# A change to a kernel

A Trainium2 kernel in Tile. Each change is traced through the code before it is run; then its result is given, and at the end why.

## The inputs

From the reference program:

~~~python
D_MODEL = 2048
BATCH = 1
SEQ = 512
DEPTH = 1
PLE_DIM = 256
A_HEADS = 16
A_KV_GROUPS = 4
A_REP = A_HEADS // A_KV_GROUPS
HEAD_DIM = 64
A_WIDTH = A_HEADS * HEAD_DIM
A_KV_WIDTH = A_KV_GROUPS * HEAD_DIM
CMP_LEN = 32
CMP_STRIDE = 16
CMP_RATIO = CMP_LEN // CMP_STRIDE
SEL_BLOCK = 64
SEL_TOP_N = 16
WINDOW = 512
Q_BLOCK = 128
FORCE_BONUS = 1000.0
B_WIDTH = D_MODEL // 2
B_GROUPS = 8
B_GROUP_DIM = B_WIDTH // B_GROUPS
B_CHUNK = 128
N_BRANCHES = 2
NEG = -1e30
EPS = 1e-6
IN_SPLITS = [A_WIDTH,
             6 * A_KV_WIDTH,
             3 * A_HEADS,
             A_WIDTH,
             2 * B_WIDTH,
             B_WIDTH,
             N_BRANCHES * D_MODEL]
IN_WIDTH = int(sum(IN_SPLITS))
SPLIT_IDX = [int(c) for c in np.cumsum(IN_SPLITS)[:-1]]
kernel_name = "hybrid_nsa_gmlp_gated_block"
_drawn_inputs = setup_inputs
def setup_inputs(seed: int = 0) -> dict:
    key = jax.random.key(seed)
    ks = jax.random.split(key, 24)
    f32 = jnp.float32
    nrm = lambda k, shape, sc: jax.random.normal(k, shape, f32) * sc
    L = DEPTH
    return {
        "x": nrm(ks[0], (BATCH, SEQ, D_MODEL), 1.0),
        "p": nrm(ks[1], (DEPTH, BATCH, SEQ, PLE_DIM), 1.0),
        "norm_g": 1.0 + nrm(ks[2], (L, D_MODEL), 0.05),
        "w_in": nrm(ks[3], (L, D_MODEL, IN_WIDTH), D_MODEL ** -0.5),
        "cmp_pe_k": nrm(ks[4], (L, CMP_LEN, HEAD_DIM), 0.1),
        "cmp_w1_k": nrm(ks[5], (L, CMP_LEN, HEAD_DIM, HEAD_DIM), (CMP_LEN * HEAD_DIM) ** -0.5),
        "cmp_w2_k": nrm(ks[6], (L, HEAD_DIM, HEAD_DIM), HEAD_DIM ** -0.5),
        "cmp_pe_v": nrm(ks[7], (L, CMP_LEN, HEAD_DIM), 0.1),
        "cmp_w1_v": nrm(ks[8], (L, CMP_LEN, HEAD_DIM, HEAD_DIM), (CMP_LEN * HEAD_DIM) ** -0.5),
        "cmp_w2_v": nrm(ks[9], (L, HEAD_DIM, HEAD_DIM), HEAD_DIM ** -0.5),
        "ln_v_g": 1.0 + nrm(ks[10], (L, B_WIDTH), 0.05),
        "ln_v_b": nrm(ks[11], (L, B_WIDTH), 0.02),
        "sgu_w": nrm(ks[12], (L, B_GROUPS, B_CHUNK, B_CHUNK), B_CHUNK ** -0.5),
        "sgu_b": 1.0 + nrm(ks[13], (L, B_GROUPS, B_CHUNK), 0.05),
        "w_up_a": nrm(ks[14], (L, A_WIDTH, D_MODEL), A_WIDTH ** -0.5),
        "w_up_b": nrm(ks[15], (L, B_WIDTH, D_MODEL), B_WIDTH ** -0.5),
        "w_out": nrm(ks[16], (L, D_MODEL, D_MODEL), D_MODEL ** -0.5),
        "w_ple": nrm(ks[17], (L, PLE_DIM, D_MODEL), PLE_DIM ** -0.5),
        "w_ple_gate": nrm(ks[18], (L, D_MODEL, D_MODEL), D_MODEL ** -0.5),
        "final_g": 1.0 + nrm(ks[19], (D_MODEL,), 0.05),
    }
def setup_inputs(seed=0):
    import zlib
    import numpy as np
    out = dict(_drawn_inputs(seed))
    spreads = {}
    factors = {'norm_g': 2.693,
     'cmp_pe_k': 8.0,
     'cmp_w1_k': 4.451,
     'cmp_w2_k': 4.421,
     'cmp_pe_v': 21.044,
     'ln_v_g': 8.0,
     'ln_v_b': 33.621,
     'sgu_b': 6.026}
    for name, (base, spread) in spreads.items():
        noise = np.random.default_rng([zlib.crc32(name.encode()), seed]).standard_normal(out[name].shape)
        drawn = base * np.exp(spread * noise) if base else spread * noise
        out[name] = __import__('jax').numpy.asarray(drawn.astype(out[name].dtype))
    for name, factor in factors.items():
        out[name] = (out[name] * factor).astype(out[name].dtype)
    return out
~~~

## The kernel

This version passes the check below.

~~~python
import math
from collections import deque
from contextlib import ExitStack
import numpy as np
import concourse.bass as bass
import concourse.tile as tile
from concourse import mybir
from concourse._compat import with_exitstack
from concourse.masks import make_identity
F32 = mybir.dt.float32
F32R = mybir.dt.float32r
BF16 = mybir.dt.bfloat16
AF = mybir.ActivationFunctionType
ALU = mybir.AluOpType
AX = mybir.AxisListType
PSUM = bass.MemoryType.PSUM
P = 128
S = 512
D = 2048
TT = S // P
KT = D // P
HEADS = 16
GROUPS = 4
HD = 64
NCMP = 32
EPS = 1e-6
MASKED = -3.0e32
C_Q, C_KV, C_G, C_ZA, C_UV, C_ZB, C_M = 0, 1024, 2560, 2608, 3632, 5680, 6704
SLOPE = [float(v) for v in np.power(
    np.float32(2.0), -8.0 * np.arange(1, HEADS + 1, dtype=np.float32) / HEADS).astype(np.float32)]
class Job:
    def __init__(self, name, kind, w, c0, cols, kt, act, evac, banks=None):
        self.name, self.kind, self.w, self.c0, self.cols, self.kt = name, kind, w, c0, cols, kt
        self.act, self.evac, self.banks = act, evac, banks
        self.per_sub = max(1, 512 // cols)
        self.per_load = 2 * self.per_sub
@with_exitstack
def kernel_body(ctx: ExitStack, tc: tile.TileContext, x, p, norm_g, w_in,
                      pe_k, w1_k, w2_k, pe_v, w1_v, w2_v, ln_g, ln_b, sgu_w, sgu_b,
                      w_up_a, w_up_b, w_out, w_ple, w_ple_gate, final_g, out):
    nc = tc.nc
    x, out = x[0], out[0]
    p = p[0, 0]
    norm_g, w_in, ln_g, ln_b, sgu_w, sgu_b = norm_g[0], w_in[0], ln_g[0], ln_b[0], sgu_w[0], sgu_b[0]
    pe_k, w1_k, w2_k, pe_v, w1_v, w2_v = pe_k[0], w1_k[0], w2_k[0], pe_v[0], w1_v[0], w2_v[0]
    w_up_a, w_up_b, w_out, w_ple, w_ple_gate = w_up_a[0], w_up_b[0], w_out[0], w_ple[0], w_ple_gate[0]
    ctx.enter_context(tc.manual_schedule())
    const = ctx.enter_context(tc.tile_pool(name="const", bufs=1))
    stream = ctx.enter_context(tc.tile_pool(name="stream", bufs=3))
    acts = ctx.enter_context(tc.tile_pool(name="acts", bufs=1))
    psum = ctx.enter_context(tc.tile_pool(name="psum", bufs=2, space=PSUM))
    def bank(kind, name):
        return psum.tile([P, 512], F32, tag=kind, name=name)
    ident = const.tile([P, P], F32, name="ident")
    make_identity(nc, ident)
    eps_t = const.tile([P, 1], F32, name="eps_t")
    nc.gpsimd.memset(eps_t, EPS)
    ph_act = ExitStack()
    actp = ph_act.enter_context(tc.tile_pool(name="actp", bufs=1, side="right"))
    act_h = actp.tile([P, KT, S], F32R, name="act_h")
    act_l = actp.tile([P, KT, S], F32R, name="act_l")
    ob_h = acts.tile([P, 8, S], F32R, name="ob_h")
    ob_l = acts.tile([P, 8, S], F32R, name="ob_l")
    def split(hi, lo, src, scale=None):
        if scale is None:
            nc.scalar.copy(hi, src)
            nc.vector.tensor_tensor(out=lo, in0=src, in1=hi.bitcast(F32), op=ALU.subtract)
        else:
            nc.scalar.mul(hi, src, scale)
            nc.vector.scalar_tensor_tensor(out=lo, in0=src, scalar=scale, in1=hi.bitcast(F32),
                                           op0=ALU.mult, op1=ALU.subtract)
    jobs, subs, loads = [], [], []
    background = deque()
    def add_job(job):
        first = 0
        while first < job.kt:
            n = min(job.per_load, job.kt - first)
            loads.append((job, first, n))
            for k in range(first, first + n, job.per_sub):
                subs.append((job, k, min(job.per_sub, first + n - k), len(loads) - 1))
            first += n
        jobs.append(job)
    raw, parts = {}, {}
    state = {"loads": 0, "subs": 0}
    def load_to(i):
        while state["loads"] <= min(i, len(loads) - 1):
            job, k0, n = loads[state["loads"]]
            t = stream.tile([P, n, job.cols], F32, tag="raw", name="raw")
            nc.sync.dma_start(t, job.w[k0 * P:(k0 + n) * P, job.c0:job.c0 + job.cols]
                              .rearrange("(k p) c -> p k c", p=P))
            raw[state["loads"]] = (t, k0)
            state["loads"] += 1
    def split_to(i):
        while state["subs"] <= min(i, len(subs) - 1):
            job, k, n, li = subs[state["subs"]]
            load_to(li + 2)
            t, k0 = raw[li]
            hi = stream.tile([P, n, job.cols], F32R, tag="hi", name="hi")
            lo = stream.tile([P, n, job.cols], F32R, tag="lo", name="lo")
            split(hi, lo, t[:, k - k0:k - k0 + n])
            parts[state["subs"]] = (hi, lo)
            state["subs"] += 1
    done = set()
    def gemm():
        si = 0
        for job in jobs:
            if job.kind == "T":
                ps = bank("g", "ps_" + job.name)
            else:
                ps = [bank(b, f"ps_{job.name}{t}") for t, b in enumerate(job.banks)]
            k = 0
            while k < job.kt:
                split_to(si + 2)
                for _ in range(2):
                    if background:
                        background.popleft()()
                n = subs[si][2]
                hi, lo = parts.pop(si)
                for j in range(n):
                    ah, al = job.act(k)
                    st, sp = k == 0, k == job.kt - 1
                    if job.kind == "T":
                        nc.tensor.matmul(ps, hi[:, j], ah, start=st, stop=False)
                        nc.tensor.matmul(ps, hi[:, j], al, start=False, stop=False)
                        nc.tensor.matmul(ps, lo[:, j], ah, start=False, stop=sp)
                        yield
                    else:
                        for t in range(TT):
                            o, sl = ps[t][:, :job.cols], slice(t * P, t * P + P)
                            nc.tensor.matmul(o, ah[:, sl], hi[:, j], start=st, stop=False)
                            nc.tensor.matmul(o, ah[:, sl], lo[:, j], start=False, stop=False)
                            nc.tensor.matmul(o, al[:, sl], hi[:, j], start=False, stop=sp)
                            if t < TT - 1:
                                yield
                        if not sp:
                            yield
                    k += 1
                si += 1
            job.evac(ps)
            done.add(job.name)
            yield
    run = None
    def fill(n):
        for _ in range(n):
            if next(run, None) is None and False:
                return
    def finish(name):
        while name not in done:
            next(run)
    ph_ab = ExitStack()
    mid = ph_ab.enter_context(tc.tile_pool(name="mid", bufs=1))
    ph_o = ExitStack()
    o32 = None
    def h_act(k):
        return act_h[:, k], act_l[:, k]
    vt = mid.tile([P, 2, TT, GROUPS, 2 * HD], F32R, name="vt")
    gates = mid.tile([P, TT, 48], F32, name="gates")
    kc_h = mid.tile([P, GROUPS, NCMP], F32R, name="kc_h")
    kc_l = mid.tile([P, GROUPS, NCMP], F32R, name="kc_l")
    vc = mid.tile([P, GROUPS, HD], F32, name="vc")
    def kk(b, g):
        return g * 2 + b
    def evac_k(b, a):
        def f(ps):
            g0, g1 = kk(b, 2 * a), kk(b, 2 * a + 1)
            lo_r, up_r = slice(0, 64), slice(64, 128)
            for dst, srow, g in ((lo_r, lo_r, g0), (up_r, up_r, g1), (up_r, lo_r, g0), (lo_r, up_r, g1)):
                nc.scalar.copy(ob_h[dst, g], ps[srow])
            for dst, srow, g in ((lo_r, lo_r, g0), (up_r, up_r, g1), (up_r, lo_r, g0), (lo_r, up_r, g1)):
                nc.vector.tensor_tensor(out=ob_l[dst, g], in0=ps[srow], in1=ob_h[srow, g].bitcast(F32),
                                        op=ALU.subtract)
        return f
    def evac_v(b):
        def f(ps):
            for t in range(TT):
                src = ps[t][:, :256].rearrange("p (g d) -> p g d", g=GROUPS)
                split(vt[:, b, t, :, 0:HD], vt[:, b, t, :, HD:], src)
                if b == 1:
                    nc.scalar.activation(gates[:, t], ps[t][:, 256:304], AF.Tanh, scale=0.5)
                    nc.vector.tensor_scalar(out=gates[:, t], in0=gates[:, t], scalar1=1.0, scalar2=0.5,
                                            op0=ALU.add, op1=ALU.mult)
        return f
    qs = {}
    def evac_q(ft):
        def f(ps):
            for hh in range(2):
                h = 2 * ft + hh
                sc = 0.125 / SLOPE[h]
                q = mid.tile([P, S], F32R, tag="qs", name=f"qs{h}", bufs=6)
                a = slice(64 * hh, 64 * hh + 64)
                b = slice(64 - 64 * hh, 128 - 64 * hh)
                nc.scalar.mul(q[a], ps[a], sc)
                nc.vector.scalar_tensor_tensor(out=q[b], in0=ps[a], scalar=sc, in1=q[a].bitcast(F32),
                                               op0=ALU.mult, op1=ALU.subtract)
                qs[h] = q
        return f
    half_done = set()
    tmp_pool = {}
    def put_o(ft, sl, t):
        if (ft, sl.start) in half_done:
            nc.vector.tensor_tensor(out=o32[:, ft, sl], in0=o32[:, ft, sl], in1=t, op=ALU.mult)
        else:
            nc.vector.tensor_copy(o32[:, ft, sl], t)
            half_done.add((ft, sl.start))
    def evac_za(ft):
        def f(ps):
            t = tmp_pool["p"].tile([P, S], F32, tag="zt", name="zt", bufs=tmp_pool["n"])
            nc.scalar.activation(t, ps, AF.Tanh, scale=0.5)
            for sl in (slice(256, 512), slice(0, 256)):
                if (ft, sl.start) in half_done:
                    nc.vector.scalar_tensor_tensor(out=t[:, sl], in0=t[:, sl], scalar=1.0, in1=ps[:, sl],
                                                   op0=ALU.add, op1=ALU.mult)
                    put_o(ft, sl, t[:, sl])
                else:
                    nc.vector.scalar_tensor_tensor(out=o32[:, ft, sl], in0=t[:, sl], scalar=1.0, in1=ps[:, sl],
                                                   op0=ALU.add, op1=ALU.mult)
                    half_done.add((ft, sl.start))
        return f
    xs, ys = ("g", "g", "s", "s"), ("t", "t", "o", "o")
    vs_b, vw_b = ("t", "t", "s", "s"), ("o", "o", "t", "t")
    tok = {}
    def evac_c(which, a):
        def f(ps):
            t = tok[which]
            g0, g1 = 2 * a, 2 * a + 1
            nc.scalar.copy(t[0:64, g0, 1:513], ps[0:64])
            nc.vector.tensor_copy(t[64:128, g1, 0:512], ps[64:128])
            nc.scalar.copy(t[64:128, g0, 0:512], ps[0:64])
            nc.vector.tensor_copy(t[0:64, g1, 1:513], ps[64:128])
        return f
    for a in range(2):
        add_job(Job(f"kc{a}", "T", w_in, C_KV + 128 * a, 128, KT, h_act, evac_c("k", a)))
    for a in range(2):
        add_job(Job(f"vc{a}", "T", w_in, C_KV + 256 + 128 * a, 128, KT, h_act, evac_c("v", a)))
    for b, c in ((0, 512), (1, 1024)):
        for a in range(2):
            add_job(Job(f"k{b}{a}", "T", w_in, C_KV + c + 128 * a, 128, KT, h_act, evac_k(b, a)))
    add_job(Job("vs", "N", w_in, C_KV + 768, 256, KT, h_act, evac_v(0), vs_b))
    add_job(Job("vw", "N", w_in, C_KV + 1280, 304, KT, h_act, evac_v(1), vw_b))
    def q_job(ft):
        add_job(Job(f"q{ft}", "T", w_in, C_Q + 128 * ft, 128, KT, h_act, evac_q(ft)))
    def z_job(ft):
        add_job(Job(f"za{ft}", "T", w_in, C_ZA + 128 * ft, 128, KT, h_act, evac_za(ft)))
    for s in "q0 q1 z0 q2 q3 z1 z2 q4 q5 z3 q6 q7 z4 z5 z6 z7".split():
        (q_job if s[0] == "q" else z_job)(int(s[1]))
    phase_b_units = 16 * 14
    c_tiles = {}
    def evac_vn(c):
        def f(ps):
            vn, st = c_tiles["vn"], c_tiles["st"]
            for t in range(TT):
                nc.scalar.activation(vn[:, t, 512 * c:512 * c + 512], ps[t], AF.Gelu_apprx_tanh)
                nc.vector.bn_stats(st[:, t, c], vn[:, t, 512 * c:512 * c + 512])
        return f
    def evac_u(ft):
        def f(ps):
            nc.scalar.activation(c_tiles["uz"][:, ft], ps, AF.Gelu_apprx_tanh)
        return f
    def evac_zb(ft):
        def f(ps):
            uz = c_tiles["uz"]
            t = tmp_pool["p"].tile([P, S], F32, tag="zt", name="zt", bufs=tmp_pool["n"])
            nc.scalar.activation(t, ps, AF.Tanh, scale=0.5)
            nc.vector.scalar_tensor_tensor(out=t, in0=t, scalar=1.0, in1=ps, op0=ALU.add, op1=ALU.mult)
            nc.vector.tensor_tensor(out=t, in0=t, in1=uz[:, ft], op=ALU.mult)
            split(ob_h[:, ft], ob_l[:, ft], t, 0.5)
        return f
    for c in range(2):
        add_job(Job(f"vn{c}", "N", w_in, C_UV + 1024 + 512 * c, 512, KT, h_act, evac_vn(c), (vs_b, vw_b)[c]))
    for ft in range(8):
        add_job(Job(f"u{ft}", "T", w_in, C_UV + 128 * ft, 128, KT, h_act, evac_u(ft)))
    for ft in range(8):
        add_job(Job(f"zb{ft}", "T", w_in, C_ZB + 128 * ft, 128, KT, h_act, evac_zb(ft)))
    oa = {}
    def oa_act(k):
        return oa["h"][:, k], oa["l"][:, k]
    def ob_act(k):
        return ob_h[:, k], ob_l[:, k]
    merge_tiles = {}
    def evac_gate(f, n):
        def e(ps):
            t = tmp_pool["p"].tile([P, S], F32, tag=f"sig{n}", name=f"sig{n}")
            nc.scalar.activation(t, ps, AF.Tanh, scale=0.5)
            merge_tiles[n] = t
            if f == KT - 1 and n == 1:
                for i in range(KT - 1):
                    background.append(merged_split(i))
        return e
    split_done = set()
    def merged_split(f):
        def e():
            split(act_h[:, f], act_l[:, f], merge_tiles["m"][:, f], 0.5)
            split_done.add(f)
            if len(split_done) == KT:
                for tt in range(TT):
                    nc.gpsimd.dma_start(x2[:, tt], x[tt * P:tt * P + P])
        return e
    def evac_up(f, n):
        def e(ps):
            t = merge_tiles[n]
            nc.vector.scalar_tensor_tensor(out=t, in0=t, scalar=1.0, in1=ps, op0=ALU.add, op1=ALU.mult)
            if n == 1:
                nc.gpsimd.tensor_tensor(out=merge_tiles["m"][:, f], in0=merge_tiles[0], in1=t, op=ALU.add)
                if f == KT - 1:
                    background.append(merged_split(f))
        return e
    for f in range(KT):
        add_job(Job(f"ma{f}", "T", w_in, C_M + 128 * f, 128, KT, h_act, evac_gate(f, 0)))
        add_job(Job(f"mb{f}", "T", w_in, C_M + D + 128 * f, 128, KT, h_act, evac_gate(f, 1)))
        add_job(Job(f"ua{f}", "T", w_up_a, 128 * f, 128, 8, oa_act, evac_up(f, 0)))
        add_job(Job(f"ub{f}", "T", w_up_b, 128 * f, 128, 8, ob_act, evac_up(f, 1)))
    def merged_act(k):
        while k not in split_done:
            background.popleft()()
        return act_h[:, k], act_l[:, k]
    def evac_out(cg):
        def e(ps):
            while len(split_done) < KT:
                background.popleft()()
            for t in range(TT):
                sl = x2[:, t, 512 * cg:512 * cg + 512]
                nc.vector.tensor_tensor(out=sl, in0=sl, in1=ps[t], op=ALU.add)
        return e
    add_job(Job("pl0", "N", w_ple, 0, 512, 2, lambda k: p_act(k), lambda ps: evac_ple(0)(ps), ys))
    for cg in range(4):
        add_job(Job(f"wo{cg}", "N", w_out, 512 * cg, 512, KT, merged_act, evac_out(cg), (xs, ys)[cg % 2]))
    def x2_act(k):
        return (oa["h"], oa["l"])[0][:, k] if k < 8 else ob_h[:, k - 8], \
            oa["l"][:, k] if k < 8 else ob_l[:, k - 8]
    f_tiles = {}
    def p_act(k):
        return f_tiles["ph"][:, k], f_tiles["pl"][:, k]
    def evac_ple(cg):
        def e(ps):
            t = f_tiles["pool"].tile([P, TT, 512], F32, tag="ple", name="ple")
            for i in range(TT):
                nc.scalar.copy(t[:, i], ps[i])
            f_tiles["ple"] = t
        return e
    def evac_ple_gate(cg):
        def e(ps):
            sg = [f_tiles["pool"].tile([P, 512], F32, tag="sg", name="sg", bufs=4) for _ in range(TT)]
            for t in range(TT):
                nc.scalar.activation(sg[t], ps[t], AF.Tanh, scale=0.5)
            for t in range(TT):
                nc.vector.scalar_tensor_tensor(out=sg[t], in0=sg[t], scalar=1.0, in1=f_tiles["ple"][:, t],
                                               op0=ALU.add, op1=ALU.mult)
                sl = x2[:, t, 512 * cg:512 * cg + 512]
                nc.vector.scalar_tensor_tensor(out=sl, in0=sg[t], scalar=0.5, in1=sl, op0=ALU.mult, op1=ALU.add)
                background.append(lambda t=t, sl=sl: nc.scalar.activation(
                    sg[t], sl, AF.Square, accum_out=f_tiles["ss"][:, t, cg:cg + 1]))
        return e
    for cg in range(4):
        if cg:
            add_job(Job(f"pl{cg}", "N", w_ple, 512 * cg, 512, 2, p_act, evac_ple(cg), ys))
        add_job(Job(f"pg{cg}", "N", w_ple_gate, 512 * cg, 512, KT, x2_act, evac_ple_gate(cg), xs))
    run = gemm()
    with tc.tile_pool(name="xin", bufs=4, side="right") as xin:
        xt = [xin.tile([P, D], F32, tag="xt", name=f"xt{t}") for t in range(TT)]
        gb = xin.tile([P, D], F32, name="gb", bufs=1)
        nc.sync.dma_start(xt[0], x[0:P])
        nc.sync.dma_start(gb, bass.AP(tensor=norm_g.tensor, offset=norm_g.offset, ap=[[0, P], [1, D]]))
        for t in range(1, TT):
            nc.sync.dma_start(xt[t], x[t * P:t * P + P])
        load_to(1)
        def normalise(t):
            sq = xin.tile([P, D], BF16, tag="sq", name="sq", bufs=1)
            st = xin.tile([P, 2], F32, tag="st", name="st")
            nc.scalar.activation(sq, xt[t], AF.Square, accum_out=st[:, 0:1])
            nc.scalar.activation(st[:, 1:2], st[:, 0:1], AF.Sqrt, bias=eps_t, scale=1.0 / D)
            nc.vector.reciprocal(st[:, 0:1], st[:, 1:2])
            nc.vector.scalar_tensor_tensor(out=xt[t], in0=xt[t], scalar=st[:, 0:1], in1=gb,
                                           op0=ALU.mult, op1=ALU.mult)
        normalise(0)
        for t in range(TT):
            if t + 1 < TT:
                normalise(t + 1)
            else:
                split_to(1)
            for kg in range(4):
                b = bank("st"[kg % 2], "ps_x")
                for j in range(4):
                    k = 4 * kg + j
                    nc.tensor.transpose(b[:, j * P:j * P + P], xt[t][:, k * P:k * P + P], ident)
                bv = b.rearrange("p (k t) -> p k t", k=4)
                split(act_h[:, 4 * kg:4 * kg + 4, t * P:t * P + P], act_l[:, 4 * kg:4 * kg + 4, t * P:t * P + P], bv)
    orow = ph_o.enter_context(tc.tile_pool(name="orow", bufs=1, side="right"))
    o32 = orow.tile([P, 8, S], F32, name="o32")
    b0 = mid.tile([P, S], F32, name="b0")
    c0 = mid.tile([P, TT, NCMP], F32, name="c0")
    cm = mid.tile([P, NCMP], F32, name="cm")
    nc.gpsimd.iota(b0, pattern=[[1, S]], base=-384, channel_multiplier=-1, allow_small_or_imprecise_dtypes=True)
    nc.gpsimd.affine_select(out=b0, in_=b0, pattern=[[-1, S]], compare_op=ALU.is_ge, fill=MASKED,
                            base=384, channel_multiplier=1)
    nc.gpsimd.iota(c0, pattern=[[-P, TT], [16, NCMP]], base=31, channel_multiplier=-1,
                   allow_small_or_imprecise_dtypes=True)
    nc.gpsimd.affine_select(out=c0, in_=c0, pattern=[[P, TT], [-16, NCMP]], compare_op=ALU.is_ge, fill=MASKED,
                            base=-31, channel_multiplier=1)
    nc.gpsimd.memset(cm, 1.0)
    nc.gpsimd.affine_select(out=cm, in_=cm, pattern=[[-16, NCMP]], compare_op=ALU.is_ge, fill=0.0,
                            base=-31, channel_multiplier=1)
    with tc.tile_pool(name="cmp", bufs=1) as cmp:
        w1t, w2t, pet = {}, {}, {}
        for n, w1, w2, pe in (("k", w1_k, w2_k, pe_k), ("v", w1_v, w2_v, pe_v)):
            w1t[n] = cmp.tile([P, 16, HD], F32, name="w1" + n)
            nc.sync.dma_start(w1t[n], w1.rearrange("l d e -> (l d) e").rearrange("(m p) e -> p m e", p=P))
            w2t[n] = cmp.tile([HD, 2, HD], F32, name="w2" + n)
            pet[n] = cmp.tile([NCMP, 2, HD], F32, name="pe" + n)
            for i in range(2):
                nc.sync.dma_start(w2t[n][:, i], w2)
                nc.sync.dma_start(pet[n][:, i], pe)
            tok[n] = cmp.tile([P, GROUPS, 546], F32, name="tok" + n)
            nc.gpsimd.memset(tok[n][:, :, 512:546], 0.0)
            nc.gpsimd.memset(tok[n][:, :, 0:1], 0.0)
        for n in "kv":
            b = bank("t", "ps_pe")
            nc.tensor.transpose(b[:, :NCMP], pet[n].rearrange("l i d -> l (i d)"), ident[:NCMP, :NCMP])
            nc.vector.tensor_copy(tok[n][0:64, 0, 513:545], b[0:64, :NCMP])
            nc.vector.tensor_copy(tok[n][64:128, 0, 512:544], b[64:128, :NCMP])
        finish("vc1")
        hid = {}
        def hidden(n):
            b = bank("o", "ps_hid")
            o = b[:HD, :132].rearrange("p (g n) -> p g n", g=GROUPS)
            for m in range(16):
                nc.tensor.matmul(o, w1t[n][:, m], tok[n][:, :, 1 + 2 * m:2 + 2 * m + 512:16],
                                 start=m == 0, stop=m == 15)
                if m % 4 == 3:
                    fill(1)
            c = cmp.tile([HD, 1], F32, name="c" + n)
            nc.vector.tensor_copy(c, b[:HD, 32:33])
            y = cmp.tile([HD, GROUPS, NCMP], F32, name="y" + n)
            nc.vector.tensor_scalar(out=y, in0=o[:, :, :NCMP], scalar1=c, scalar2=None, op0=ALU.add)
            t = cmp.tile([HD, GROUPS, NCMP], F32, name="t" + n)
            nc.scalar.activation(t, y, AF.Tanh, scale=0.5)
            nc.vector.scalar_tensor_tensor(out=y, in0=t, scalar=1.0, in1=y, op0=ALU.add, op1=ALU.mult)
            if n == "k":
                h = cmp.tile([HD, GROUPS, NCMP], F32, name="hidk")
                nc.vector.tensor_scalar(out=h, in0=y, scalar1=0.5, scalar2=None, op0=ALU.mult)
            else:
                h = cmp.tile([HD, GROUPS, 4, NCMP], F32, name="hidv")
                for r in range(4):
                    nc.vector.tensor_scalar(out=h[:, :, r], in0=y, scalar1=0.5, scalar2=None, op0=ALU.mult)
            hid[n] = h
        fill(4)
        hidden("k")
        fill(6)
        hidden("v")
        fill(6)
        b = bank("o", "ps_kc")
        nc.tensor.matmul(b[:, :128], w2t["k"].rearrange("e i f -> e (i f)"),
                         hid["k"].rearrange("e g n -> e (g n)"), start=True, stop=True)
        split(kc_h, kc_l, b[:, :128].rearrange("p (g n) -> p g n", g=GROUPS))
        b = bank("o", "ps_vc")
        for g in range(GROUPS):
            nc.tensor.matmul(b[:, g * HD:g * HD + HD], hid["v"][:, g].rearrange("e r n -> e (r n)"),
                             w2t["v"][:, 0], start=True, stop=True)
        nc.vector.tensor_copy(vc, b[:, :256].rearrange("p (g d) -> p g d", g=GROUPS))
        finish("q1")
    ph_b = ph_ab.enter_context(ExitStack())
    att = ph_b.enter_context(tc.tile_pool(name="att", bufs=1))
    tmp_pool.update(p=att, n=1)
    kcp = att.tile([P, 2, 224], F32R, name="kcp")
    vcb = att.tile([P, 2, P], F32, name="vcb")
    nc.vector.memset(kcp.bitcast(F32), 0.0)
    nc.gpsimd.memset(vcb, 0.0)
    slots = []
    for ft in range(8):
        slots += [(ft, 3, (0,)), (ft, 3, (1,)), (ft, 2, (0,)), (ft, 2, (1,)), (ft, 1, (0, 1)), (ft, 0, (0, 1))]
    prob, obank, oc_t, pct_t = {}, {}, {}, {}
    MOVE = {}
    def scores(s):
        ft, i, br = slots[s]
        finish(f"q{ft}")
        g, n = ft // 2, (i + 1) * P
        st = att.tile([P, 2, 2, 2], F32, tag="st", name="st", bufs=4)
        pts = []
        for hh in range(2):
            h = 2 * ft + hh
            b = bank("s", "ps_s")
            q = qs[h][:, i * P:i * P + P]
            o = b[:, :len(br) * n].rearrange("p (b n) -> p b n", b=len(br))
            s0 = kk(br[0], g)
            nc.tensor.matmul(o, q, ob_h[:, s0:s0 + len(br), :n], start=True, stop=False)
            nc.tensor.matmul(o, q, ob_l[:, s0:s0 + len(br), :n], start=False, stop=True)
            pt = att.tile([P, S], F32, tag="prob", name="prob", bufs=4)
            for j in range(len(br)):
                nc.vector.tensor_tensor_reduce(
                    out=pt[:, j * n:j * n + n], in0=o[:, j], in1=b0[:, 512 - n:], scale=-SLOPE[h], scalar=3.0e38,
                    op0=ALU.add, op1=ALU.min, accum_out=st[:, 0, j, hh:hh + 1])
            pts.append(pt)
        for hh in range(2):
            for j in range(len(br)):
                sl = pts[hh][:, j * n:j * n + n]
                nc.scalar.activation(sl, sl, AF.Exp, bias=st[:, 0, j, hh:hh + 1], scale=-1.0,
                                     accum_out=st[:, 1, j, hh:hh + 1])
        prob[s] = (pts, st)
    def weigh(s):
        ft, i, br = slots[s]
        n, nb = (i + 1) * P, len(br)
        pts, st = prob[s]
        nc.vector.reciprocal(st[:, 1, :nb], st[:, 1, :nb])
        gv = gates[:, i].rearrange("p (b h) -> p b h", b=3)[:, 1 + br[0]:1 + br[0] + nb, 2 * ft:2 * ft + 2]
        nc.vector.tensor_tensor(out=st[:, 0, :nb], in0=st[:, 1, :nb], in1=gv, op=ALU.mult)
        for hh in range(2):
            for j in range(nb):
                sl = pts[hh][:, j * n:j * n + n]
                nc.vector.tensor_scalar(out=sl, in0=sl, scalar1=st[:, 0, j, hh:hh + 1], scalar2=None, op0=ALU.mult)
    def blocks(s):
        ft, i, br = slots[s]
        if i == 0:
            return [[(0, 0), (1, 0)]]
        res = []
        for j in range(len(br)):
            ks = list(range(i + 1))
            for a in range(0, len(ks), 2):
                res.append([(j, k) for k in ks[a:a + 2]])
        return res
    moved = {}
    def transpose_probs(s, bi):
        ft, i, br = slots[s]
        n = (i + 1) * P
        pts, _ = prob[s]
        bl = blocks(s)[bi]
        b = bank("t", "ps_t")
        for e, (j, k) in enumerate(bl):
            for hh in range(2):
                c = j * n + k * P
                nc.tensor.transpose(b[:, (2 * e + hh) * P:(2 * e + hh + 1) * P], pts[hh][:, c:c + P], ident)
        w = 256 * len(bl)
        hi = att.tile([P, S], F32R, tag="pth", name="pth", bufs=3)
        lo = att.tile([P, S], F32R, tag="ptl", name="ptl", bufs=3)
        split(hi[:, :w], lo[:, :w], b[:, :w])
        moved[s, bi] = (hi, lo)
    def values(s, bi):
        ft, i, br = slots[s]
        g = ft // 2
        bl = blocks(s)
        hi, lo = moved.pop((s, bi))
        if i % 2 == 1 and br[0] == 0 and bi == 0:
            obank[ft, i // 2] = bank("o", "ps_o")
        o = obank[ft, i // 2][:, (i % 2) * 256:(i % 2) * 256 + 256]
        for e, (j, k) in enumerate(bl[bi]):
            w = vt[:, br[j], k, g]
            first = br[j] == 0 and bi == 0 and e == 0
            last = br[j] == 1 and bi == len(bl) - 1 and e == len(bl[bi]) - 1
            nc.tensor.matmul(o, w, hi[:, e * 256:e * 256 + 256], start=first, stop=False)
            nc.tensor.matmul(o, w, lo[:, e * 256:e * 256 + 256], start=False, stop=last)
        if i % 2 == 0 and br[-1] == 1 and bi == len(bl) - 1:
            fold(ft, i // 2)
    def fold(ft, hf):
        o = obank.pop((ft, hf)).rearrange("p (i h q) -> p i h q", i=2, h=2)
        t = att.tile([P, 2, P], F32, tag="fold", name="fold", bufs=2)
        sl = slice(256 * hf, 256 * hf + 256)
        nc.scalar.copy(t[0:64], o[64:128, :, 0])
        nc.scalar.copy(t[64:128], o[0:64, :, 1])
        nc.vector.tensor_tensor(out=t[0:64], in0=t[0:64], in1=o[0:64, :, 0], op=ALU.add)
        nc.vector.tensor_tensor(out=t[64:128], in0=t[64:128], in1=o[64:128, :, 1], op=ALU.add)
        tf = t.rearrange("p i q -> p (i q)")
        nc.vector.tensor_tensor(out=tf, in0=tf, in1=oc_t[ft][:, sl], op=ALU.add)
        put_o(ft, sl, tf)
    def cmp_scores(g):
        for ft in (2 * g, 2 * g + 1):
            finish(f"q{ft}")
        for j, t in ((0, kc_h), (1, kc_l)):
            nc.gpsimd.tensor_copy(kcp[:, j, 96:128], t[:, g].bitcast(F32))
        b = bank("t", "ps_c")
        for r in range(4):
            for j in range(2):
                nc.tensor.matmul(b, kcp[:, j, 96 - 32 * r:224 - 32 * r], qs[4 * g + r],
                                 start=r == 0 and j == 0, stop=r == 3 and j == 1)
        t = att.tile([P, S], F32, tag="ct", name="ct", bufs=2)
        nc.scalar.copy(t, b)
        pct_t["s"] = t
    def cmp_softmax(g):
        b = bank("t", "ps_c")
        for i in range(TT):
            nc.tensor.transpose(b[:, i * P:i * P + P], pct_t["s"][:, i * P:i * P + P], ident)
        c = att.tile([P, TT, 4, NCMP], F32, tag="ct", name="cs", bufs=2)
        st = att.tile([P, 2, TT, 4], F32, tag="cst", name="cst", bufs=2)
        nc.vector.tensor_tensor(out=c, in0=b.rearrange("p (i r n) -> p i r n", i=TT, r=4),
                                in1=c0.unsqueeze(2).to_broadcast([P, TT, 4, NCMP]), op=ALU.add)
        nc.vector.tensor_reduce(out=st[:, 0], in_=c, axis=AX.X, op=ALU.max)
        nc.vector.tensor_tensor(out=c, in0=c, in1=st[:, 0].unsqueeze(3).to_broadcast([P, TT, 4, NCMP]),
                                op=ALU.subtract)
        for r in range(4):
            nc.scalar.activation(c[:, :, r], c[:, :, r], AF.Exp, scale=SLOPE[4 * g + r])
        pct_t["c"] = (c, st)
    def cmp_weigh(g):
        c, st = pct_t["c"]
        nc.vector.tensor_reduce(out=st[:, 0], in_=c, axis=AX.X, op=ALU.add)
        nc.vector.reciprocal(st[:, 0], st[:, 0])
        nc.vector.tensor_tensor(out=st[:, 1], in0=st[:, 0], in1=gates[:, :, 4 * g:4 * g + 4], op=ALU.mult)
        nc.gpsimd.tensor_tensor(out=c, in0=c, in1=st[:, 1].unsqueeze(3).to_broadcast([P, TT, 4, NCMP]), op=ALU.mult)
        nc.gpsimd.tensor_tensor(out=c[:, 0], in0=c[:, 0], in1=cm.unsqueeze(1).to_broadcast([P, 4, NCMP]), op=ALU.mult)
    def cmp_transpose(g):
        c, _ = pct_t["c"]
        b = bank("t", "ps_c")
        for i in range(TT):
            nc.tensor.transpose(b[:, i * P:i * P + P], c[:, i].rearrange("p r n -> p (r n)"), ident)
        t = att.tile([P, S], F32, tag="pct", name="pct")
        nc.scalar.copy(t, b)
        pct_t["p"] = t
        for r in range(4):
            nc.gpsimd.tensor_copy(vcb[32 * r:32 * r + 32, r // 2, (r % 2) * HD:(r % 2) * HD + HD],
                                  vc[32 * r:32 * r + 32, g])
    def cmp_values(ft):
        b = bank("t", "ps_c")
        nc.tensor.matmul(b, vcb[:, ft % 2], pct_t["p"], start=True, stop=True)
        t = att.tile([P, S], F32, tag="oc", name="oc", bufs=2)
        nc.scalar.copy(t, b)
        oc_t[ft] = t
    for f in (cmp_scores, cmp_softmax, cmp_weigh, cmp_transpose):
        f(0)
        fill(5)
    n = len(slots)
    credit, per_period = 0.0, (phase_b_units - 20) / (n + 0.5)
    for s in range(n + 2):
        events = []
        if s < n:
            ft, j = slots[s][0], s % 6
            events.append((scores, s))
            if ft % 2 == 1 and ft < 7 and j >= 3:
                g = (ft + 1) // 2
                events += {3: [(cmp_scores, g)], 4: [(cmp_softmax, g)], 5: [(cmp_weigh, g)]}[j]
            if ft % 2 == 0 and ft > 0 and j == 0:
                events.append((cmp_transpose, ft // 2))
            if j == 1:
                events.append((cmp_values, ft))
        tq = [(transpose_probs, s - 1, bi) for bi in range(len(blocks(s - 1)))] if 1 <= s <= n else []
        vq = [(values, s - 2, bi) for bi in range(len(blocks(s - 2)))] if s >= 2 else []
        for i in range(2):
            events += vq[i:i + 1] + tq[i:i + 1]
        if s < n:
            events.append((weigh, s))
        share = per_period / sum(e[0] not in (weigh, cmp_weigh) for e in events)
        for e in events:
            e[0](*e[1:])
            if e[0] not in (weigh, cmp_weigh):
                credit += share
                fill(int(credit))
                credit -= int(credit)
    finish("za7")
    ph_ab.close()
    oap = ctx.enter_context(tc.tile_pool(name="oap", bufs=1))
    oa["h"] = oap.tile([P, 8, S], F32R, name="oa_h")
    oa["l"] = oap.tile([P, 8, S], F32R, name="oa_l")
    for ft in range(8):
        background.append(lambda ft=ft: split(oa["h"][:, ft], oa["l"][:, ft], o32[:, ft], 0.5))
    with tc.tile_pool(name="mlp", bufs=1) as mlp:
        vn = mlp.tile([P, TT, 1024], F32, name="vn")
        st = mlp.tile([P, TT, 2, 6], F32, name="bst")
        ws = mlp.tile([P, 8, P], F32, name="ws")
        bs = mlp.tile([P, 8, P], F32, name="bs")
        tri = mlp.tile([P, P], F32, name="tri")
        c_tiles.update(vn=vn, st=st)
        nc.sync.dma_start(ws, sgu_w.rearrange("g t s -> t g s"))
        nc.sync.dma_start(bs, bass.AP(tensor=sgu_b.tensor, offset=sgu_b.offset, ap=[[0, P], [P, 8], [1, P]]))
        nc.gpsimd.memset(tri, 1.0)
        nc.gpsimd.affine_select(out=tri, in_=tri, pattern=[[1, P]], compare_op=ALU.is_ge, fill=0.0,
                                base=0, channel_multiplier=-1)
        fill(16)
        for hf in range(2):
            b = bank("o", "ps_w")
            for j in range(4):
                nc.tensor.transpose(b[:, j * P:j * P + P], ws[:, 4 * hf + j], ident)
            nc.vector.tensor_tensor(out=ws[:, 4 * hf:4 * hf + 4], in0=b.rearrange("p (g t) -> p g t", g=4),
                                    in1=tri.unsqueeze(1).to_broadcast([P, 4, P]), op=ALU.mult)
        while background:
            fill(4)
        ph_o.close()
        with tc.tile_pool(name="uzp", bufs=1) as uzp:
            uz = uzp.tile([P, 8, S], F32, name="uz")
            c_tiles["uz"] = uz
            tmp_pool.update(p=uzp, n=2)
            mv = uzp.tile([P, TT, 2], F32, name="mv")
            sd = uzp.tile([P, TT], F32, name="sd")
            zt0 = uzp.tile([P, S], F32, tag="zt", name="zt0", bufs=2)
            nc.gpsimd.memset(zt0[:, 0:1], 0.0)
            with tc.tile_pool(name="lnp", bufs=1) as lnp:
                lg = lnp.tile([P, 1024], F32, name="lg")
                lb = lnp.tile([P, 1024], F32, name="lb")
                for t, src in ((lg, ln_g), (lb, ln_b)):
                    nc.sync.dma_start(t, bass.AP(tensor=src.tensor, offset=src.offset, ap=[[0, P], [1, 1024]]))
                finish("vn1")
                for t in range(TT):
                    nc.vector.bn_aggr(mv[:, t], st[:, t])
                nc.scalar.activation(sd, mv[:, :, 1], AF.Sqrt, bias=eps_t)
                nc.vector.reciprocal(sd, sd)
                for t in range(TT):
                    nc.vector.tensor_scalar(out=vn[:, t], in0=vn[:, t], scalar1=mv[:, t, 0:1], scalar2=sd[:, t:t + 1],
                                            op0=ALU.subtract, op1=ALU.mult)
                    nc.gpsimd.tensor_tensor(out=vn[:, t], in0=vn[:, t], in1=lg, op=ALU.mult)
                    nc.gpsimd.tensor_tensor(out=vn[:, t], in0=vn[:, t], in1=lb, op=ALU.add)
            for g in range(8):
                finish(f"u{g}")
                if g < 2:
                    continue
                for gg in ((0, 1, 2) if g == 2 else (g,)):
                    b = bank("st"[gg % 2], "ps_sv")
                    for c in range(TT):
                        nc.tensor.matmul(b[:, c * P:c * P + P], vn[:, c, gg * P:gg * P + P], ws[:, gg],
                                         start=True, stop=True)
                    sv = vn[:, :, gg * P:gg * P + P]
                    nc.vector.tensor_tensor(out=sv, in0=b.rearrange("p (c t) -> p c t", c=TT),
                                            in1=bs[:, gg].unsqueeze(1).to_broadcast([P, TT, P]), op=ALU.add)
                    nc.gpsimd.tensor_tensor(out=uz[:, gg].rearrange("p (c t) -> p c t", c=TT),
                                            in0=uz[:, gg].rearrange("p (c t) -> p c t", c=TT), in1=sv, op=ALU.mult)
                    fill(3)
            finish("zb7")
    mp = ctx.enter_context(tc.tile_pool(name="mp", bufs=1))
    m32 = mp.tile([P, KT, S], F32, name="m32")
    merge_tiles["m"] = m32
    x2 = m32.rearrange("p f t -> p (f t)").rearrange("p (t c) -> p t c", t=TT)
    fp = ctx.enter_context(tc.tile_pool(name="fp", bufs=1))
    f_tiles["ph"] = fp.tile([P, 2, S], F32R, name="ph")
    f_tiles["pl"] = fp.tile([P, 2, S], F32R, name="pl")
    f_tiles["ss"] = fp.tile([P, TT, 4], F32, name="ss")
    with tc.tile_pool(name="sigp", bufs=2) as sigp:
        tmp_pool["p"] = sigp
        p_nat = sigp.tile([P, TT, 256], F32, name="p_nat", bufs=1)
        nc.gpsimd.dma_start(p_nat, p.rearrange("(t p) c -> p t c", p=P))
        finish("ua8")
        for j in range(2):
            b = bank("o", "ps_p")
            for t in range(TT):
                nc.tensor.transpose(b[:, t * P:t * P + P], p_nat[:, t, j * P:j * P + P], ident)
            split(f_tiles["ph"][:, j], f_tiles["pl"][:, j], b)
        finish(f"ub{KT - 1}")
    ple0 = ctx.enter_context(tc.tile_pool(name="ple0", bufs=1))
    f_tiles["pool"] = ple0
    free_banks = {0: "gs", 1: "to", 2: "gs", 3: "to"}
    for cg in range(4):
        finish(f"wo{cg}")
        if cg == 3:
            ph_act.close()
            fq = f_tiles["pool"] = ctx.enter_context(tc.tile_pool(name="fq", bufs=2))
        fill(6)
        for j in range(4):
            k = 4 * cg + j
            b = bank(free_banks[cg][j % 2], "ps_x2")
            for t in range(TT):
                nc.tensor.transpose(b[:, t * P:t * P + P], x2[:, t, k * P:k * P + P], ident)
            h, l = x2_act(k)
            split(h, l, b)
            if cg < 3:
                fill(4)
            else:
                fill(8)
    fg = fq.tile([P, D], F32, name="fg", bufs=1)
    nc.gpsimd.dma_start(fg, bass.AP(tensor=final_g.tensor, offset=final_g.offset, ap=[[0, P], [1, D]]))
    finish("pg3")
    while background:
        background.popleft()()
    ss = f_tiles["ss"]
    tot = fp.tile([P, TT], F32, name="tot", bufs=1)
    for t in range(TT):
        nc.vector.tensor_reduce(out=tot[:, t:t + 1], in_=ss[:, t], axis=AX.X, op=ALU.add)
    nc.scalar.activation(tot, tot, AF.Sqrt, bias=eps_t, scale=1.0 / D)
    nc.vector.reciprocal(tot, tot)
    for t in range(TT):
        nc.vector.scalar_tensor_tensor(out=x2[:, t], in0=x2[:, t], scalar=tot[:, t:t + 1], in1=fg,
                                       op0=ALU.mult, op1=ALU.mult)
        nc.sync.dma_start(out[t * P:t * P + P], x2[:, t])
_INS = ["x", "p", "norm_g", "w_in", "cmp_pe_k", "cmp_w1_k", "cmp_w2_k", "cmp_pe_v", "cmp_w1_v", "cmp_w2_v",
        "ln_v_g", "ln_v_b", "sgu_w", "sgu_b", "w_up_a", "w_up_b", "w_out", "w_ple", "w_ple_gate", "final_g"]
_OUTS = [((1, 512, 2048), "float32")]
def kernel(**inputs):
    import concourse.bacc as _bacc
    from concourse.bass_utils import run_bass_kernel_spmd as _run
    nc = _bacc.Bacc("TRN2", target_bir_lowering=False, num_devices=1)
    arrays, args = {}, []
    for name in _INS:
        a = np.ascontiguousarray(inputs[name])
        arrays[f"in_{name}_dram"] = a
        args.append(nc.dram_tensor(f"in_{name}_dram", a.shape, mybir.dt.from_np(a.dtype), kind="ExternalInput").ap())
    for i, (shape, dtype) in enumerate(_OUTS):
        dt = mybir.dt.from_np(np.dtype(dtype))
        args.append(nc.dram_tensor(f"out_{i}_dram", shape, dt, kind="ExternalOutput").ap())
    with tile.TileContext(nc) as tc:
        kernel_body(tc, *args)
    r = _run(nc, [arrays], core_ids=[0])
    return r.results[0]["out_0_dram"]
~~~

## The check

Each version is built for the chip and then run in the instruction-level simulator with its race detector on. The run must end, and the outputs must be finite and agree with the reference within bounds. A version can fail by a data race, a semaphore race, a deadlock, NaN or inf, wrong values, a read of memory that it has not written, or a refusal by the build. The simulator fills memory that was never written with NaN and refuses most reads of bytes that still belong to an earlier tile. Tile gives a tile its slot at its first write; tiles of one tag take their slots in the order in which the code first writes them, while other ready work may be reordered; a deadlock over slots is found when the kernel is built.

## Change 1, to the kernel above

~~~diff
--- before.py
+++ after.py
@@ -473,7 +473,7 @@
         ft, i, br = slots[s]
         finish(f"q{ft}")
         g, n = ft // 2, (i + 1) * P
-        st = att.tile([P, 2, 2, 2], F32, tag="st", name="st", bufs=4)
+        st = att.tile([P, 2, 2, 2], F32, tag="st", name="st", bufs=6)
         pts = []
         for hh in range(2):
             h = 2 * ft + hh
@@ -483,7 +483,7 @@
             s0 = kk(br[0], g)
             nc.tensor.matmul(o, q, ob_h[:, s0:s0 + len(br), :n], start=True, stop=False)
             nc.tensor.matmul(o, q, ob_l[:, s0:s0 + len(br), :n], start=False, stop=True)
-            pt = att.tile([P, S], F32, tag="prob", name="prob", bufs=4)
+            pt = att.tile([P, S], F32, tag="prob", name="prob", bufs=6)
             for j in range(len(br)):
                 nc.vector.tensor_tensor_reduce(
                     out=pt[:, j * n:j * n + n], in0=o[:, j], in1=b0[:, 512 - n:], scale=-SLOPE[h], scalar=3.0e38,
@@ -550,7 +550,7 @@
             fold(ft, i // 2)
     def fold(ft, hf):
         o = obank.pop((ft, hf)).rearrange("p (i h q) -> p i h q", i=2, h=2)
-        t = att.tile([P, 2, P], F32, tag="fold", name="fold", bufs=2)
+        t = att.tile([P, 2, P], F32, tag="fold", name="fold")
         sl = slice(256 * hf, 256 * hf + 256)
         nc.scalar.copy(t[0:64], o[64:128, :, 0])
         nc.scalar.copy(t[64:128], o[0:64, :, 1])
@@ -569,14 +569,14 @@
             for j in range(2):
                 nc.tensor.matmul(b, kcp[:, j, 96 - 32 * r:224 - 32 * r], qs[4 * g + r],
                                  start=r == 0 and j == 0, stop=r == 3 and j == 1)
-        t = att.tile([P, S], F32, tag="ct", name="ct", bufs=2)
+        t = att.tile([P, S], F32, tag="ct", name="ct")
         nc.scalar.copy(t, b)
         pct_t["s"] = t
     def cmp_softmax(g):
         b = bank("t", "ps_c")
         for i in range(TT):
             nc.tensor.transpose(b[:, i * P:i * P + P], pct_t["s"][:, i * P:i * P + P], ident)
-        c = att.tile([P, TT, 4, NCMP], F32, tag="ct", name="cs", bufs=2)
+        c = att.tile([P, TT, 4, NCMP], F32, tag="ct", name="cs")
         st = att.tile([P, 2, TT, 4], F32, tag="cst", name="cst", bufs=2)
         nc.vector.tensor_tensor(out=c, in0=b.rearrange("p (i r n) -> p i r n", i=TT, r=4),
                                 in1=c0.unsqueeze(2).to_broadcast([P, TT, 4, NCMP]), op=ALU.add)
@@ -607,7 +607,7 @@
     def cmp_values(ft):
         b = bank("t", "ps_c")
         nc.tensor.matmul(b, vcb[:, ft % 2], pct_t["p"], start=True, stop=True)
-        t = att.tile([P, S], F32, tag="oc", name="oc", bufs=2)
+        t = att.tile([P, S], F32, tag="oc", name="oc")
         nc.scalar.copy(t, b)
         oc_t[ft] = t
     for f in (cmp_scores, cmp_softmax, cmp_weigh, cmp_transpose):
@@ -615,24 +615,23 @@
         fill(5)
     n = len(slots)
     credit, per_period = 0.0, (phase_b_units - 20) / (n + 0.5)
-    for s in range(n + 2):
+    for s in range(n + 3):
         events = []
         if s < n:
             ft, j = slots[s][0], s % 6
             events.append((scores, s))
-            if ft % 2 == 1 and ft < 7 and j >= 3:
-                g = (ft + 1) // 2
-                events += {3: [(cmp_scores, g)], 4: [(cmp_softmax, g)], 5: [(cmp_weigh, g)]}[j]
-            if ft % 2 == 0 and ft > 0 and j == 0:
-                events.append((cmp_transpose, ft // 2))
-            if j == 1:
+            if ft % 2 == 1 and ft < 7 and j >= 4:
+                events.append(((cmp_scores, cmp_softmax)[j - 4], (ft + 1) // 2))
+            if ft % 2 == 0 and ft > 0 and j < 2:
+                events.append(((cmp_weigh, cmp_transpose)[j], ft // 2))
+            if j == 2:
                 events.append((cmp_values, ft))
-        tq = [(transpose_probs, s - 1, bi) for bi in range(len(blocks(s - 1)))] if 1 <= s <= n else []
-        vq = [(values, s - 2, bi) for bi in range(len(blocks(s - 2)))] if s >= 2 else []
+        if 1 <= s <= n:
+            events.append((weigh, s - 1))
+        tq = [(transpose_probs, s - 2, bi) for bi in range(len(blocks(s - 2)))] if 2 <= s <= n + 1 else []
+        vq = [(values, s - 3, bi) for bi in range(len(blocks(s - 3)))] if s >= 3 else []
         for i in range(2):
             events += vq[i:i + 1] + tq[i:i + 1]
-        if s < n:
-            events.append((weigh, s))
         share = per_period / sum(e[0] not in (weigh, cmp_weigh) for e in events)
         for e in events:
             e[0](*e[1:])
~~~

### Trace

1. The diff, hunk by hunk.
 - `st` of `scores`: tag "st", `bufs` 4 to 6.
 - `pt`: tag "prob", 4 to 6.
 - `fold`: tag "fold", 2 to the pool default, and `att` has `bufs=1`.
 - Both "ct" tiles: 2 to 1.
 - `cmp_values`: tag "oc", 2 to 1.
 - Loop: `range(n + 3)`. `weigh` runs one period after `scores`, `transpose_probs` two after, `values` three after. `cmp_scores`, `cmp_softmax`, `cmp_weigh`, `cmp_transpose` and `cmp_values` each move one period later.

2. Space in `att`. "prob" gains 2 x 2048 = 4096 B and "st" gains two small tiles. "ct" loses 2048 B, "oc" 2048 B and "fold" 1024 B. The net is about 1 KiB less, so no new shortage arises.

3. Are six "prob" slots enough? At period s, `scores(s)` writes two tiles first. Slot s-1 still awaits `weigh(s-1)`, and slot s-2 awaits `(transpose_probs, s - 2, bi)` later in the same period. Live tiles are 2 x 3 = 6, and slot s-3 was transposed in period s-1. "st" needs only slots s and s-1, since its last reader is `weigh`. Both counts close.

4. Do the chains see their data in order? `scores(0)` runs at s=0, `weigh(0)` at s=1, transposes at s=2, values at s=3. Within s=1 the order is `scores(1)` then `weigh(0)`; `prob[0]` exists. At the end: `weigh(47)` at s=48 under `1 <= s <= n`, transposes of 47 at s=49 under `2 <= s <= n + 1`, values of 47 at s=50. The last trip is s=50. In that period the event count is one, so `share` does not divide by zero. This closes.

5. "pth"/"ptl" keep 3 slots. With two blocks per slot, period s runs v0(s-3), t0(s-2), v1(s-3), t1(s-2). Before it two tiles are live; after v0 and t0 still two. The peak stays within 3.

6. "ct" with one slot. `cmp_scores` writes `t`; `cmp_softmax` transposes `pct_t["s"]` into PSUM and only then writes `c`. That order permits one slot. The last reader of `c` is `cmp_transpose(g)`, at j=1 of even ft (s=13 for g=1), and the next `cmp_scores` comes at j=4 of odd ft (s=22). The start-up group is similar: `cmp_transpose(0)` precedes the loop, and `cmp_scores(1)` is at s=10. This closes.

7. "fold" with one slot. `fold` writes `t`, adds, and hands it to `put_o`, whose op is the last reader. The next fold is wholly later in the code. Nothing between needs a second slot.

8. `pct` and `vcb`. `cmp_transpose(1)` at s=13 rewrites both. Their previous last reader is `cmp_values(1)`, at s=8. `cmp_values(2)` reads them at s=14, after the write. This closes.

9. Query tiles, tag "qs", 6 slots. `cmp_scores(1)` at s=10 calls `finish("q3")`. The q3 tiles take the q0 slots, last read by `scores(5)`. `cmp_scores(2)` at s=22 forces q5, which takes the q2 slots, last read by `scores(17)`. `cmp_scores(3)` at s=34 forces q7, which needs `scores(29)`. All were written earlier, so these close.

10. "oc" with one slot: is `oc_t[ft]` dead when `cmp_values(ft + 1)` writes? Its readers are the two folds: `nc.vector.tensor_tensor(out=tf, in0=tf, in1=oc_t[ft][:, sl], op=ALU.add)`.
 - For ft=0, `cmp_values(0)` runs at s=2 (`if j == 2`).
 - `fold(0, 1)` comes with slot 3, `(0, 2, (1,))`, whose values are at s=6.
 - `fold(0, 0)` comes with slot 5, `(0, 0, (0, 1))`: i=0 is even, `br[-1] == 1`, one block. Its values are at s = 5 + 3 = 8.
 - At s=8, `slots[8]` has ft=1 and j = 8 % 6 = 2, so `cmp_values(1)` also belongs to that period.

11. The order inside s=8: `scores(8)`, then `(cmp_values, 1)`, then `weigh(7)`, then `values(5, 0)`, which calls `fold(0, 0)`. So `nc.scalar.copy(t, b)` into the new "oc" tile is written before the last read of the old one. Before the change the same overlap existed (both at s=7), and two slots carried it. With one slot, the copy waits for the release of oc(0).

12. Can the release still arrive? oc(0) is released after the VectorE add of `fold(0, 0)`. That add takes `tf`, filled first by `nc.scalar.copy(t[0:64], o[64:128, :, 0])` and its pair, on ScalarE, written after the blocked copy. The Trainium skill's PSUM page states that the ScalarE queue is strict FIFO. So the cycle is: oc(1) copy on ScalarE waits for the VectorE add; the add waits for the ScalarE fold copies; these stand behind the oc(1) copy.

13. Could the fold be moved ahead of the copy? Its inputs do not depend on oc(1): `moved[5, 0]` was made at s=7, and the "o" bank was already taken. A free scheduler could do it. The kernel, however, enters `tc.manual_schedule()`, and its code interleaves events and `fill` by hand, which points to the written order being kept. The printed lines do not show that context's inside, so some doubt remains. No line writes `fold(0, 0)` earlier: `fill` only advances projection jobs.

14. The remaining loop end. A "T" job takes 17 units, so za7 completes at 14 x 17 = 238. Fills total about 20 + 51 x 4.2 = 234, plus about 7 units forced by `finish`. Any start of vn0 falls after the last `values`, where its "t" and "s" banks have no later phase-B users. This closes.

15. Weighing. Steps 2 to 9 and 14 close. Step 10 finds a single "oc" slot whose old tile is still to be read when its successor's first write is placed, and step 12 closes the cycle on ScalarE's in-order queue. It is met first at s=8, with ft=0 and 1, and does not depend on data. The forecast is a slot deadlock found at build; a pass would need the builder to lift the fold over the blocked copy.

Verdict before the run: it deadlocks (chance of passing: 8 in 100).

### Result

The version deadlocked.

~~~text
DeadlockException: Deadlock detected!
Tile raw_2334 (needed by I-2335, InstDMACopy from kernel.py::89) is waiting for a slot of tag 'raw' (without tag= or offset=, a tile's tag is its name) of pool 'stream' (bufs=3); all of that tag's slots are held by raw_1956, raw_2084, raw_2215.
Tile ps_t_2288 (needed by I-2289, InstMatmult from kernel.py::529) is waiting for a slot of tag 't' of pool 'psum' (bufs=2); all of that tag's slots are held by ps_c_2247, ps_t_2276.
Tile oc_2249 (needed by I-2250, InstTensorCopy from kernel.py::611) is waiting for a slot of tag 'oc' (without tag= or offset=, a tile's tag is its name) of pool 'att' (bufs=1); all of that tag's slots are held by oc_1878.
If the tiles on a line above must be live at the same time, raise bufs= for their tag or give some of them another tag.
  line 779, in kernel: with tile.TileContext(nc) as tc:
~~~

## Why change 1 failed

Another version passed the same check. Against the failing version:

~~~diff
--- before.py
+++ after.py
@@ -624,7 +624,7 @@
                 events.append(((cmp_scores, cmp_softmax)[j - 4], (ft + 1) // 2))
             if ft % 2 == 0 and ft > 0 and j < 2:
                 events.append(((cmp_weigh, cmp_transpose)[j], ft // 2))
-            if j == 2:
+            if j == 3:
                 events.append((cmp_values, ft))
         if 1 <= s <= n:
             events.append((weigh, s - 1))
~~~

The change gives tag "oc" one slot, since `t = att.tile([P, S], F32, tag="oc", name="oc")` now has the pool's default, and leaves `if j == 2: events.append((cmp_values, ft))` too early. `fold(0, 0)` belongs to slot 5, whose `values` run at s = 8. At s = 8, `cmp_values(1)` is appended before `values`, so its `nc.scalar.copy(t, b)` into oc_2249 (I-2250) precedes the last read of oc_1878, the add with `oc_t[ft][:, sl]`. That add needs the two `nc.scalar.copy` lines of `fold`, which stand behind the waiting copy on ScalarE. `tc.manual_schedule()` keeps ScalarE in that written order; the cycle closes.

The "oc" line names the root. The others are likely followers: ps_c_2247 keeps its "t" bank because the copy is blocked, ps_t_2276 (probably slot 6's first block) waits for its `split` copy, and raw loads stop for the same reason.

In the passing kernel the two events also share s = 7, but `bufs=2` covered them. The repair's `if j == 3` puts `cmp_values(1)` at s = 9, after the fold at s = 8 and, for ft = 0, at s = 3, before the first fold at s = 6. The order now fits one slot, which cures the cycle.

On a chip. The build stops while the instructions are being ordered, so no program exists and nothing reaches a chip.

The trace in hindsight. Steps 10 to 12 decided it: fold at s = 5 + 3 = 8, the new "oc" write earlier in the same period, ScalarE order closing the cycle. The recount agrees elsewhere: six "prob" tiles live, "pth" peaking at two, 14 x 17 = 238 units, forced units 6 at s = 22 and 1 at s = 34. Step 13 rested on the inside of `tc.manual_schedule()`, which is not printed; the message settles that doubt, since oc_2249 waits for oc_1878 and the fold was not lifted over the copy. The message says nothing against the "ct", "fold" or "qs" steps; the version with `if j == 3` keeps those lines and passed.

To carry over. When a tag's `bufs` falls to one while a pipeline gains a period, place the successor's first write against the old tile's last read within that same period, and check whether that read depends on work queued behind the write on one in-order engine.
